# A change to a kernel

A Trainium2 kernel in raw Bass. Each change is traced through the code before it is run; then its result is given, and at the end why.

## The inputs

From the reference program:

~~~python
D_MODEL = 1024
BATCH = 1
SEQ = 1024
DEPTH = 1
DEC_BATCH = 8
DEC_SEQ = 8
PAST_LEN = 1024
PAGE_SIZE = 128
HEAD_DIM = 64
HEADS_PER_GROUP = 4
WINDOWS = (128, 512, 2048)
DILATIONS = (1, 4, 16)
N_GROUPS = len(WINDOWS)
N_ATTN_HEADS = N_GROUPS * HEADS_PER_GROUP
ATTN_WIDTH = N_ATTN_HEADS * HEAD_DIM
ATTN_OUT = HEADS_PER_GROUP * HEAD_DIM
ATTN_SCALE = HEAD_DIM ** -0.5
ROPE_THETA = 10000.0
CONV_WIDTH = 768
CONV_K = 3
IN_SPLITS = (ATTN_WIDTH, 2 * ATTN_WIDTH, 3 * ATTN_WIDTH,
             3 * ATTN_WIDTH + CONV_WIDTH, 3 * ATTN_WIDTH + 2 * CONV_WIDTH,
             3 * ATTN_WIDTH + 3 * CONV_WIDTH, 3 * ATTN_WIDTH + 3 * CONV_WIDTH + D_MODEL)
IN_WIDTH = 3 * ATTN_WIDTH + 3 * CONV_WIDTH + 2 * D_MODEL
N_KEYS = 128
N_EXPERTS = N_KEYS * N_KEYS
PEER_HEADS = 8
PEER_TOPK = 16
PEER_KEY_DIM = 256
PEER_BLOCK = 128
NORM_EPS = 1e-6
kernel_name = 'hybrid_dilated_swa_shortconv_peer_step'
_drawn_inputs = setup_inputs
def setup_inputs(seed: int = 0) -> dict:
    key = jax.random.key(seed)
    ks = iter(jax.random.split(key, 32))
    def nrm(shape, scale):
        return jax.random.normal(next(ks), shape, jnp.float32) * scale
    cache_len = [min(w, PAST_LEN) for w in WINDOWS]
    return {
        'x_prompt': nrm((BATCH, SEQ, D_MODEL), 1.0),
        'x_sample': nrm((DEC_BATCH, DEC_SEQ, D_MODEL), 1.0),
        'cache_kv0': nrm((DEPTH, DEC_BATCH, cache_len[0], 2, HEADS_PER_GROUP, HEAD_DIM), 1.0),
        'cache_kv1': nrm((DEPTH, DEC_BATCH, cache_len[1], 2, HEADS_PER_GROUP, HEAD_DIM), 1.0),
        'cache_kv2': nrm((DEPTH, DEC_BATCH, cache_len[2], 2, HEADS_PER_GROUP, HEAD_DIM), 1.0),
        'state_conv': nrm((DEPTH, DEC_BATCH, CONV_K - 1, CONV_WIDTH), 1.0),
        'c_prompt': nrm((BATCH, D_MODEL), 1.0),
        'c_sample': nrm((DEC_BATCH, D_MODEL), 1.0),
        'norm1_g': 1.0 + nrm((DEPTH, D_MODEL), 0.1),
        'norm2_g': 1.0 + nrm((DEPTH, D_MODEL), 0.1),
        'norm_f_g': 1.0 + nrm((D_MODEL,), 0.1),
        'w_ada': nrm((DEPTH, D_MODEL, 6 * D_MODEL), 0.5 * D_MODEL ** -0.5),
        'b_ada': nrm((DEPTH, 6 * D_MODEL), 0.02),
        'w_in': nrm((DEPTH, D_MODEL, IN_WIDTH), D_MODEL ** -0.5),
        'conv_w': nrm((DEPTH, CONV_K, CONV_WIDTH), CONV_K ** -0.5),
        'w_attn_o': nrm((DEPTH, ATTN_OUT, D_MODEL), ATTN_OUT ** -0.5),
        'w_conv_o': nrm((DEPTH, CONV_WIDTH, D_MODEL), CONV_WIDTH ** -0.5),
        'w_o': nrm((DEPTH, D_MODEL, D_MODEL), D_MODEL ** -0.5),
        'w_query': nrm((DEPTH, D_MODEL, PEER_HEADS * PEER_KEY_DIM), D_MODEL ** -0.5),
        'sub_keys': nrm((DEPTH, 2, N_KEYS, PEER_KEY_DIM // 2), (PEER_KEY_DIM // 2) ** -0.5),
        'expert_u': nrm((DEPTH, N_EXPERTS, D_MODEL), D_MODEL ** -0.5),
        'expert_v': nrm((DEPTH, N_EXPERTS, D_MODEL), PEER_HEADS ** -0.5),
    }
def setup_inputs(seed=0):
    import zlib
    import numpy as np
    out = dict(_drawn_inputs(seed))
    spreads = {}
    factors = {'cache_kv0': 4.717, 'cache_kv1': 4.689, 'cache_kv2': 6.475, 'norm2_g': 2.784}
    for name, (base, spread) in spreads.items():
        noise = np.random.default_rng([zlib.crc32(name.encode()), seed]).standard_normal(out[name].shape)
        drawn = base * np.exp(spread * noise) if base else spread * noise
        out[name] = __import__('jax').numpy.asarray(drawn.astype(out[name].dtype))
    for name, factor in factors.items():
        out[name] = (out[name] * factor).astype(out[name].dtype)
    return out
~~~

## The kernel

This version passes the check below. Parts that the changes do not touch are left out, as marked.

~~~python
from contextlib import ExitStack
import concourse.bass as bass
import numpy as np
from concourse import mybir
F32 = mybir.dt.float32
BF16 = mybir.dt.bfloat16
U32 = mybir.dt.uint32
ALU = mybir.AluOpType
ACT = mybir.ActivationFunctionType
AX = mybir.AxisListType.X
P = 128
D = 1024
DC = D // P
SEQ = 1024
NSEQ = 8
NEW = 8
NS = NSEQ * NEW
TOK = SEQ + NS
PT = SEQ // P
NT = PT + 1
PAST = 1024
HD = 64
# ... lines 23 to 28 left out
CW = 768
# ... lines 30 to 33 left out
C_Q, C_K, C_V, C_B = 0, AW, 2 * AW, 3 * AW
C_GA = 3 * AW + 3 * CW
C_GC = C_GA + D
HEADS = 8
KEYS = 128
TOPK = 16
# ... lines 40 to 42 left out
def rows_of(t):
    return P if t < PT else NS
# ... lines 45 to 92 left out
class Names:
# ... lines 94 to 100 left out
    def sb(self, name, shape, dt=F32):
        return self.ctx.enter_context(self.nc.sbuf_tensor(f"{self.name}_{name}", shape, dt))
    def ps(self, name, shape, dt=F32):
        return self.ctx.enter_context(self.nc.psum_tensor(f"{self.name}_{name}", shape, dt))
    def sem(self, name):
        self.used.append(self.nc.alloc_semaphore(f"{self.name}_{name}"))
        return self.used[-1]
    def sems(self, name, n):
        return [self.sem(f"{name}{i}") for i in range(n)]
def rep_rows(src, row0, rows, reps, stride, col, n):
    return bass.AP(src.tensor, src.offset + row0 * stride + col, [[stride, rows], [0, reps], [1, n]])
def ada(nc, io, keep):
    with ExitStack() as ctx:
        n = Names(nc, ctx, "ada")
        NQ = 1 + NSEQ
        W, NG, RING = 512, 6 * D // 512, 3
# ... lines 117 to 190 left out
def norm(nc, io, keep):
    with ExitStack() as ctx:
# ... lines 193 to 201 left out
        scaled, shifted, turned, kept = n.sem("scaled"), n.sem("shifted"), n.sem("turned"), n.sem("kept")
# ... lines 203 to 227 left out
        def _(act):
            act.wait_ge(eps_set, 1)
            for t in range(NT):
# ... lines 231 to 237 left out
                act.activation(rt[0:R, t:t + 1], ss[0:R, t:t + 1], ACT.Sqrt, bias=eps[0:R, :],
                               scale=1.0 / D).then_inc(rooted, 1)
# ... lines 240 to 268 left out
def qkv(nc, io, keep):
    with ExitStack() as ctx:
        n = Names(nc, ctx, "qkv")
        W, RING, ROT = 384, 3, 4
# ... lines 273 to 290 left out
        def store(eng, kv, t, j, a, b, src, sem):
            if t == PT:
                dst = io["kvs"][j][:, kv, a - j * 256:b - j * 256]
            else:
                first = (t * P) - (SEQ - CACHE_OUT[j])
                if first < 0:
                    return 0
                dst = io["kvp"][j][first:first + P, kv, a - j * 256:b - j * 256]
            eng.dma_start(dst, src).then_inc(sem, 16)
            return 1
        CACHE_OUT = tuple(min(x, SEQ) for x in WINDOWS)
# ... lines 302 to 318 left out
        def _(pool):
            for i in range(2 * NT, NR):
# ... lines 321 to 323 left out
                for j, a, b in heads(g):
                    at = a - (g % 2) * W
# ... lines 326 to 337 left out
        def _(pe):
            def turn(i):
                g, t = divmod(i, NT)
                R = rows_of(t)
                pe.wait_ge(rot_done, i + 1)
                if i >= 2:
                    pe.wait_ge(kept, i - 1)
                for j in range(3):
                    last = pe.transpose(psT[:, i % 2, j * P:j * P + R], rot[0:R, i % ROT, j * P:(j + 1) * P],
                                        keep["ident"][0:R, 0:R])
                last.then_inc(turned, 1)
# ... lines 349 to 391 left out
        def _(act):
            for i in range(NR):
# ... lines 394 to 398 left out
                dst = full[:, pr:pr + 3, t * P:(t + 1) * P] if t < PT else samp[:, pr:pr + 3, :]
                act.wait_ge(turned, i + 1)
                act.activation(dst, src, ACT.Copy).then_inc(kept, 1)
            for i in range(NR, NG * NT):
                g, t = divmod(i, NT)
                R = rows_of(t)
                at = (g - 4) * W
                dst = V[:, t, at:at + W] if t < PT else Vs[:, at:at + W]
                act.wait_ge(z_done, i + 1)
                act.activation(dst, psZ[0:R, i % 3, 0:W], ACT.Copy).then_inc(v_kept, 1)
def attend(nc, io, keep):
    with ExitStack() as ctx:
# ... lines 411 to 424 left out
        qT, kT, V, oT, ident = keep["qT"], keep["kT"], keep["V"], keep["oT"], keep["ident"]
        blocks = [key_blocks(it // SLOTS) for it in range(NI)]
        first = [0]
# ... lines 428 to 434 left out
        def _(pe):
            def scores(it):
                t, h = divmod(it, SLOTS)
                lane = HD * (h % 2)
                if it:
                    pe.wait_ge(expd, it)
                bl, at = blocks[it], 0
                while at < len(bl):
                    g, kb = bl[at]
                    run = 1
                    while at + run < len(bl) and bl[at + run][0] == g and (at + run) % 4:
                        run += 1
                    dst = psS[:, at * P:(at + run) * P]
                    m0 = mask_block(g, t, kb)
                    pe.matmul(dst, identb[:], mask[:, m0 * P:(m0 + run) * P], start=True, stop=False)
                    pair = 2 * g + h // 2
                    last = pe.matmul(dst, qT[lane:lane + HD, pair, t * P:(t + 1) * P],
                                     kT[lane:lane + HD, pair, kb * P:(kb + run) * P], start=False, stop=True)
                    at += run
                last.then_inc(scored, 1)
            def outputs(it):
# ... lines 456 to 459 left out
                def turn(j):
                    b = first[it] + j
                    if b >= 2:
                        pe.wait_ge(kept, b - 1)
                    for i in range(4 * j, min(4 * j + 4, len(bl))):
                        last = pe.transpose(psT[:, b % 2, (i % 4) * P:(i % 4 + 1) * P],
                                            prob[:, it % 2, i * P:(i + 1) * P], ident[:])
                    last.then_inc(turned, 1)
                def weigh(j):
                    b = first[it] + j
                    pe.wait_ge(kept, b + 1)
                    if it >= 2 and j == 0:
                        pe.wait_ge(scaled, it - 1)
                        if it % 2 and t and h == 1:
                            pe.wait_ge(o_kept, t)
                    for i in range(4 * j, min(4 * j + 4, len(bl))):
                        g, kb = bl[i]
                        last = pe.matmul(psO[:, it % 2, 0:HD], pT[:, b % TR, (i % 4) * P:(i % 4 + 1) * P],
                                         V[:, kb, (g * SLOTS + h) * HD:(g * SLOTS + h + 1) * HD],
                                         start=(i == 0), stop=(i == len(bl) - 1))
                    last.then_inc(summed, 1)
# ... lines 481 to 523 left out
        def _(act):
# ... lines 525 to 537 left out
            for it in range(NI):
# ... lines 539 to 545 left out
                act.activation(o[:, t % 2, h * HD:(h + 1) * HD], psO[:, it % 2, 0:HD], ACT.Copy,
                               scale=rden[:, it:it + 1]).then_inc(scaled, 1)
# ... lines 548 to 550 left out
def sampled(nc, io, keep):
    with ExitStack() as ctx:
        n = Names(nc, ctx, "smp")
        QB = 4
# ... lines 555 to 558 left out
        mask, S, pr = n.sb("mask", [P, SCOLS]), n.sb("S", [P, SCOLS]), n.sb("pr", [P, SCOLS])
# ... lines 560 to 562 left out
        k_in, v_in, mask_in = n.sems("k_loaded", 2), n.sems("v_loaded", QB), n.sem("mask_loaded")
# ... lines 564 to 569 left out
        qTs, kTs, Vs, oT, ident = keep["qTs"], keep["kTs"], keep["Vs"], keep["oT"], keep["ident"]
# ... lines 571 to 593 left out
        def _(pool):
            pool.memset(qz[:], 0.0).then_inc(q_clear, 1)
            pool.wait_ge(q_clear, 1)
            for r in range(2):
                if r:
                    pool.wait_ge(scored, 1)
                for g in range(GROUPS):
                    for b in range(QB):
                        for h in range(SLOTS):
                            lane, pair = HD * (h % 2), h // 2
                            at = b * 32 + h * NEW
# ... lines 605 to 612 left out
        def _(pe):
# ... lines 614 to 624 left out
            def scores(b):
                q, r = b % QB, b // QB
                pe.wait_ge(k_kept, NB6 * (b + 1))
                if q == 0:
                    pe.wait_ge(q_set, 48 * (r + 1))
                    if r:
                        pe.wait_ge(masked, 2)
                for pair in range(2):
                    for at, m, g in ((0, 4, 1), (4, 4, 2), (8, 1, 0)):
                        last = pe.matmul(psS[:, at * P:(at + m) * P], qz[:, g, q, pair, :],
                                         kTc[:, b % 2, pair, at * P:(at + m) * P],
                                         start=(q == 0 and pair == 0), stop=(q == QB - 1 and pair == 1))
                if q == QB - 1:
                    for g in range(GROUPS):
                        for q2 in range(QB):
                            for pair in range(2):
                                last = pe.matmul(psS[:, 3 * 512 + g * NS:3 * 512 + (g + 1) * NS],
                                                 qz[:, g, q2, pair, :], kTs[:, 2 * g + pair, :],
                                                 start=(q2 == 0 and pair == 0), stop=(q2 == QB - 1 and pair == 1))
                    last.then_inc(scored, 1)
                else:
                    last.then_inc(scored_part, 1)
            def outputs(r):
# ... lines 648 to 663 left out
                for q in range(QB):
                    pe.wait_ge(v_in[q], 64 * (r + 1))
                    for pair in range(2):
                        dst = psO[:, (2 * q + pair) * 32:(2 * q + pair + 1) * 32]
# ... lines 668 to 683 left out
        def _(dve):
            for r in range(2):
# ... lines 686 to 702 left out
                dve.tensor_tensor(S[:, SNEW:SCOLS], psS[:, 3 * 512:3 * 512 + GROUPS * NS], mask[:, SNEW:SCOLS],
                                  ALU.add).then_inc(masked, 1)
# ... lines 705 to 707 left out
                dve.tensor_scalar(nm[:, r:r + 1], mx[:, r:r + 1], -SCALE, None, ALU.mult).then_inc(negated, 1)
# ... lines 709 to 711 left out
                dve.tensor_scalar(pr[:], pr[:], rden[:, r:r + 1], None, ALU.mult).then_inc(normed, 1)
                for j in range(TB):
# ... lines 714 to 717 left out
                    else:
                        dve.tensor_copy(pT[:, 8, :], psT[:, j, 0:P]).then_inc(p_kept, 1)
                        dve.tensor_copy(pT[0:NS, 9:12, :].rearrange("p j c -> p (j c)"),
                                        psT[0:NS, j, P:4 * P]).then_inc(p_kept, 1)
                dve.wait_ge(summed, r + 1)
                for pair in range(2):
                    for e in range(2):
# ... lines 725 to 727 left out
                        at = SEQ + QB * r * NEW
                        dst = oT[lane:lane + HD, pair, at:at + QB * NEW].rearrange("p (q i) -> p q i", i=NEW)
                        dve.tensor_copy(dst, src).then_inc(o_kept, 1)
# ... lines 731 to 739 left out
def conv(nc, io, keep):
    with ExitStack() as ctx:
# ... lines 742 to 751 left out
        w_in, small_in = n.sems("w_loaded", 2), n.sem("state_loaded")
# ... lines 753 to 756 left out
        hT, zT, ident = keep["hT"], keep["zT"], keep["ident"]
# ... lines 758 to 760 left out
        def _(sp):
            for j in range(CT):
                if j >= 2:
                    sp.wait_ge(z_done, 3 * (j - 1))
                for s in range(3):
                    at = C_B + s * CW + j * P
                    sp.dma_start(w[:, j % 2, :, s, :], w_v[:, :, at:at + P]).then_inc(w_in[j % 2], 16)
# ... lines 768 to 799 left out
        def _(act):
            act.wait_ge(st_turned, 1)
            act.activation(stT[:].rearrange("p j c -> p (j c)"), psT[:, 0, 0:CT * RS], ACT.Copy).then_inc(st_kept, 1)
            for i in range(NI):
# ... lines 804 to 808 left out
                act.activation(cg[:, i % 2, 0:m], psZ[:, i % 2, 1, 0:m], ACT.Copy).then_inc(c_kept, 1)
            NTL = 2 + 2 * NSEQ
            act.wait_ge(t_turned, 1)
            act.activation(tailT[:, 0:512], psT[0:NTL, 0, :], ACT.Copy).then_inc(t_kept, 1)
            act.activation(tailT[:, 512:CW], psT[0:NTL, 1, 0:CW - 512], ACT.Copy).then_inc(t_kept, 1)
        @block.vector
        def _(dve):
# ... lines 816 to 819 left out
            for i in range(NI):
                j, s = divmod(i, 3)
                a, m = SEGS[s]
                if s < 2:
                    U = lambda d: up[:, j % 2, 2 + a - d:2 + a - d + m]
                    shape = lambda ap: ap
                else:
                    U = lambda d: us[:, j % 2, :, 2 - d:2 - d + NEW]
# ... lines 828 to 831 left out
                dve.tensor_tensor(U(0), shape(cg[:, i % 2, 0:m]), shape(psZ[:, i % 2, 2, 0:m]),
                                  ALU.mult).then_inc(u_done, 1)
# ... lines 834 to 837 left out
                dve.tensor_scalar(shape(y0[:, i % 2, 0:m]), U(2), stT[:, j, 2 * NSEQ:2 * NSEQ + 1], None,
                                  ALU.mult).then_inc(y_done, 1)
                dve.wait_ge(y_done, 3 * i + 1)
                dve.scalar_tensor_tensor(out=shape(y1[:, i % 2, 0:m]), in0=U(1), scalar=stT[:, j, 2 * NSEQ + 1:2 * NSEQ + 2],
                                         in1=shape(y0[:, i % 2, 0:m]), op0=ALU.mult, op1=ALU.add).then_inc(y_done, 1)
                dve.wait_ge(y_done, 3 * i + 2)
                dve.scalar_tensor_tensor(out=shape(y2[:, i % 2, 0:m]), in0=U(0), scalar=stT[:, j, 2 * NSEQ + 2:2 * NSEQ + 3],
                                         in1=shape(y1[:, i % 2, 0:m]), op0=ALU.mult, op1=ALU.add).then_inc(y_done, 1)
                dve.wait_ge(y_done, 3 * i + 3)
                dve.tensor_tensor(zT[:, j, a:a + m], y2[:, i % 2, 0:m], psZ[:, i % 2, 0, 0:m],
                                  ALU.mult).then_inc(gated, 1)
# ... lines 849 to 853 left out
def mix(nc, io, keep):
    with ExitStack() as ctx:
# ... lines 856 to 862 left out
        w_in = n.sems("w_loaded", 2)
        z_done, gates, weighed, mixed = n.sem("z"), n.sem("gates"), n.sem("weighed"), n.sem("mixed")
# ... lines 865 to 892 left out
        def _(act):
            for i in range(NI):
# ... lines 895 to 898 left out
                for q in range(2):
                    act.activation(sg[:, i % 2, q, 0:m], psZ[:, i % 2, 2 * q, 0:m], ACT.Sigmoid).then_inc(gates, 1)
        @block.vector
        def _(dve):
            for i in range(NI):
                j, s = divmod(i, 3)
                a, m = SEGS[s]
                dve.wait_ge(gates, 2 * (i + 1))
                if i >= 2:
                    dve.wait_ge(mixed, i - 1)
                for q in range(2):
                    dve.tensor_tensor(br[:, i % 2, q, 0:m], sg[:, i % 2, q, 0:m], psZ[:, i % 2, 2 * q + 1, 0:m],
                                      ALU.mult).then_inc(weighed, 1)
                dve.wait_ge(weighed, 2 * (i + 1))
                dve.tensor_tensor(mT[:, j, a:a + m], br[:, i % 2, 0, 0:m], br[:, i % 2, 1, 0:m],
                                  ALU.add).then_inc(mixed, 1)
def out(nc, io, keep):
    with ExitStack() as ctx:
        n = Names(nc, ctx, "out")
        w = n.sb("w", [P, DC, D])
        gate, x, y, x1 = n.sb("gate", [P, 2, D]), n.sb("x", [P, 2, D]), n.sb("y", [P, 2, D]), n.sb("x1", [P, 2, D])
        psM = n.ps("psM", [P, 2, D])
        w_in, x_in, rows_in = n.sems("w_loaded", 2), n.sems("x_loaded", 2), n.sem("rows_loaded")
        projected, gated, added, stored = n.sem("projected"), n.sem("gated"), n.sem("added"), n.sems("stored", 2)
# ... lines 923 to 938 left out
        def _(pool):
            for t in range(NT):
                R = rows_of(t)
# ... lines 942 to 946 left out
        def _(pe):
            for t in range(NT):
                R = rows_of(t)
# ... lines 950 to 959 left out
        def _(dve):
            dve.wait_ge(rows_in, 32)
            for t in range(NT):
                R = rows_of(t)
# ... lines 964 to 966 left out
                dve.tensor_tensor(y[0:R, t % 2, :], psM[0:R, t % 2, :], gate[0:R, t // PT, :],
                                  ALU.mult).then_inc(gated, 1)
# ... lines 969 to 972 left out
                dve.tensor_tensor(x1[0:R, t % 2, :], y[0:R, t % 2, :], x[0:R, t % 2, :], ALU.add).then_inc(added, 1)
def wait_apart(eng, sem, value, passed):
    eng.wait_ge(sem, value)
    if not isinstance(value, int):
        eng.sem_inc(passed, 1)
class Link:
    def __init__(self, eng, sem):
        self.eng, self.sem, self.n = eng, sem, 0
# ... lines 981 to 983 left out
    def wait(self):
        self.eng.wait_ge(self.sem, self.n)
    def restart(self):
        self.wait()
        self.eng.sem_clear(self.sem)
        self.n = 0
def peer(nc, io, keep):
# ... lines 991 to 1001 stand in the diff
        eps, ss, rt, rs, ssf, rtf, rsf = (small[:, i:i + 1] for i in range(7))
        qn, qT, sc, sc2 = (n.sb(x, [P, K2]) for x in ("qn", "qT", "sc", "sc2"))
        v12, i12 = n.sb("v12", [P, 2, TOPK]), n.sb("i12", [P, 2, TOPK], U32)
        cand, cand2 = n.sb("cand", [P, TOPK, TOPK]), n.sb("cand2", [P, TOPK, TOPK])
        best, pos, ab = n.sb("best", [P, TOPK]), n.sb("pos", [P, TOPK], U32), n.sb("ab", [P, 2, TOPK], U32)
# ... lines 1007 to 1018 stand in the diff
        sk_turned, eps_set = n.sem("sk_turned"), n.sem("eps_set")
        squared, rooted, scaled, shifted = n.sem("squared"), n.sem("rooted"), n.sem("scaled"), n.sem("shifted")
        turned, hT_kept = n.sem("turned"), n.sem("hT_kept")
        q_done, q_kept, qt_done, qt_kept = n.sem("q"), n.sem("q_kept"), n.sem("qt"), n.sem("qt_kept")
        s_done, s_kept = n.sem("s"), n.sem("s_kept")
# ... lines 1024 to 1031 stand in the diff
        ident = keep["ident"]
# ... lines 1033 to 1038 stand in the diff
                if after:
                    sp.wait_ge(scaled, t + 1)
                    sp.dma_start(xp[0:after, :], x1_rows(t + 1, after)).then_inc(xp_in, 16)
                if not isinstance(t, int) or t:
                    sp.wait_ge(y_done, t)
                    sp.dma_start(io["y_prompt"][bass.ds((t - 1) * P, P), :], y[:]).then_inc(stored, 16)
                sp.dma_start(xf[0:R, :], x1_rows(t, R)).then_inc(xf_in, 16)
# ... lines 1046 to 1056 left out
            with sp.Fori(1, PT - 1) as t:
                tile(t, P, P)
            sp.wait_ge(shifted, PT)
            load_rows(sp, io, gain, PT, 4 * D, row_in)
            load_rows(sp, io, shift, PT, 3 * D, row_in)
            tile(PT - 1, P, NS)
            sp.wait_ge(y_done, PT)
            load_rows(sp, io, gate2, PT, 5 * D, gate_in)
            tile(PT, NS)
            sp.wait_ge(y_done, NT)
            sp.dma_start(io["y_sample"], y[0:NS, :]).then_inc(stored, 16)
            sp.wait_ge(stored, 16 * NT)
        @block.gpsimd
# ... lines 1070 to 1090 stand in the diff
            with pool.Fori(1, S0 // 2) as q:
                step(2 * q, 0, P, P)
                step(2 * q + 1, 1, P, P)
            step(S0, 0, NS, P)
            step(S0 + 1, 1, NS, NS)
            with pool.Fori(S0 // 2 + 1, LAST // 2) as q:
                step(2 * q, 0, NS, NS)
                step(2 * q + 1, 1, NS, NS)
# ... lines 1099 to 1120 stand in the diff
                last.then_inc(s_done, 1)
            pe.wait_ge(const_in, 32)
            for i in range(2):
# ... lines 1124 to 1158 stand in the diff
                act.wait_ge(xp_in, 16 * (t + 1))
                act.activation(sq[0:R, :], xp[0:R, :], ACT.Square, accum_out=ss[0:R, :]).then_inc(squared, 1)
                act.wait_ge(squared, t + 1)
                act.activation(rt[0:R, :], ss[0:R, :], ACT.Sqrt, bias=eps[0:R, :], scale=1.0 / D).then_inc(rooted, 1)
                act.wait_ge(turned, t + 1)
                for i in range(2):
                    src = psT[:, i * 512:(i + 1) * 512].rearrange("p (c r) -> p c r", r=P)[:, :, 0:R]
                    act.activation(h2T[:, 4 * i:4 * i + 4, 0:R], src, ACT.Copy).then_inc(hT_kept, 1)
            def scores(j, R):
                act.wait_ge(q_done, j + 1)
                act.activation(qn[0:R, :], psQ[0:R, 0:KD], ACT.Copy).then_inc(q_kept, 1)
                act.wait_ge(qt_done, j + 1)
                src = psQT[:, 0:2 * P].rearrange("p (i r) -> p i r", r=P)[:, :, 0:R]
                act.activation(qT[:].rearrange("p (i r) -> p i r", r=P)[:, :, 0:R], src, ACT.Copy).then_inc(qt_kept, 1)
                act.wait_ge(s_done, j + 1)
                if not isinstance(j, int) or j:
                    act.wait_ge(best_neg, j)
                act.activation(sc[0:R, :], psS[0:R, 0:K2], ACT.Copy).then_inc(s_kept, 1)
            def gate(j, R):
                act.wait_ge(best_neg, j + 1)
                if not isinstance(j, int) or j:
                    act.wait_ge(gate_used, j)
                act.activation(eg[0:R, :], best[0:R, :], ACT.Exp, bias=nbest[0:R, :],
                               accum_out=dg[0:R, :]).then_inc(gate_exp, 1)
            def final(t, R):
                act.wait_ge(x2_done, t + 1)
                act.activation(sq[0:R, :], x2[0:R, :], ACT.Square, accum_out=ssf[0:R, :]).then_inc(f_squared, 1)
# ... lines 1186 to 1200 stand in the diff
                    final(t - 1, P)
            act.wait_ge(eps_set, 1)
            act.wait_ge(sk_turned, 1)
# ... lines 1204 to 1213 stand in the diff
            link = Link(dve, own)
            def prep(t, R):
                dve.wait_ge(row_in, 32 if R == P else 64)
                dve.wait_ge(rooted, t + 1)
                link(dve.reciprocal(rs[0:R, :], rt[0:R, :]))
                link.wait()
                dve.scalar_tensor_tensor(out=m[0:R, :], in0=xp[0:R, :], scalar=rs[0:R, :], in1=gain[0:R, :],
# ... lines 1221 to 1232 stand in the diff
                    link(dve.max_index(i12[0:R, i, 0:8], v12[0:R, i, 0:8], a))
                    link(dve.match_replace(b, v12[0:R, i, 0:8], a, LOW))
                halves(second)
                halves(lambda i, a, b: link(dve.max(v12[0:R, i, 8:16], b)))
                halves(lambda i, a, b: link(dve.max_index(i12[0:R, i, 8:16], v12[0:R, i, 8:16], b)))
                c, c2 = (x[0:R].rearrange("p a b -> p (a b)") for x in (cand, cand2))
                link(dve.tensor_tensor(cand[0:R], v12[0:R, 0, :].unsqueeze(2).broadcast_to([R, TOPK, TOPK]),
                                       v12[0:R, 1:2, :].broadcast_to([R, TOPK, TOPK]), ALU.add))
                link.wait()
                link(dve.max(best[0:R, 0:8], c))
                link.wait()
                link(dve.max_index(pos[0:R, 0:8], best[0:R, 0:8], c))
                link(dve.match_replace(c2, best[0:R, 0:8], c, LOW))
                link.wait()
                link(dve.max(best[0:R, 8:16], c2))
                link.wait()
                dve.tensor_scalar(nbest[0:R, :], best[0:R, 0:1], -1.0, None, ALU.mult).then_inc(best_neg, 1)
                link(dve.max_index(pos[0:R, 8:16], best[0:R, 8:16], c2))
                link.wait()
                link(dve.tensor_scalar(ab[0:R, 0, :], pos[0:R, :], 4, None, ALU.logical_shift_right))
                link(dve.tensor_scalar(ab[0:R, 1, :], pos[0:R, :], 15, None, ALU.bitwise_and))
                link.wait()
                shape = [R, 2, TOPK, TOPK]
                link(dve.tensor_tensor(eq[0:R], ab[0:R].unsqueeze(3).broadcast_to(shape),
                                       iota[0:R].unsqueeze(1).unsqueeze(1).broadcast_to(shape), ALU.is_equal))
                link.wait()
                link(dve.tensor_tensor(pick[0:R], eq[0:R], i12[0:R].unsqueeze(2).broadcast_to(shape), ALU.mult))
# ... lines 1260 to 1274 stand in the diff
                dve.wait_ge(xf_in, 16 * (t + 1))
                dve.tensor_tensor(x2[0:R, :], m[0:R, :], xf[0:R, :], ALU.add).then_inc(x2_done, 1)
                dve.wait_ge(f_rooted, t + 1)
                link(dve.reciprocal(rsf[0:R, :], rtf[0:R, :]))
                link.wait()
                if not isinstance(t, int) or t:
                    dve.wait_ge(stored, 16 * t)
                dve.scalar_tensor_tensor(out=y[0:R, :], in0=x2[0:R, :], scalar=rsf[0:R, :], in1=gainf[0:R, :],
                                         op0=ALU.mult, op1=ALU.mult).then_inc(y_done, 1)
            def dot(s, k, R):
# ... lines 1285 to 1300 stand in the diff
                link.wait()
                link(dve.tensor_scalar(g2[0:R, :], g1[0:R, :], 0.044715, 1.0, ALU.mult, ALU.add))
                link.wait()
                link(dve.tensor_tensor(g1[0:R, :], g2[0:R, :], a, ALU.mult))
                link.wait()
                dve.tensor_scalar(g3[0:R, :], g1[0:R, :], -50.0, None, ALU.max).then_inc(gelu_in, 1)
                dve.wait_ge(gelu_exp, s + 1)
                link(dve.tensor_scalar(g1[0:R, :], g4[0:R, :], 1.0, None, ALU.add))
                link.wait()
                link(dve.reciprocal(g2[0:R, :], g1[0:R, :]))
# ... lines 1311 to 1354 stand in the diff
        top = Names(nc, whole, "keep")
        keep = {"ident": top.sb("ident", [P, P])}
        ada(nc, io, keep)
        with ExitStack() as front:
# ... lines 1359 to 1362 left out
            with ExitStack() as heads:
                s = Names(nc, heads, "smp")
                keep["qTs"], keep["kTs"] = s.sb("qTs", [P, 6, NS]), s.sb("kTs", [P, 6, NS])
                keep["Vs"] = s.sb("Vs", [NS, AW])
# ... lines 1367 to 1382 left out
def kernel(x_prompt, x_sample, cache_kv0, cache_kv1, cache_kv2, state_conv, c_prompt, c_sample, norm1_g, norm2_g,
           norm_f_g, w_ada, b_ada, w_in, conv_w, w_attn_o, w_conv_o, w_o, w_query, sub_keys, expert_u, expert_v):
    import concourse.bacc as bacc
    from concourse.bass_utils import run_bass_kernel_spmd
    a = {
        "x_prompt": x_prompt[0], "x_sample": x_sample.reshape(NS, D), "state_conv": state_conv.reshape(2 * NSEQ, CW),
# ... lines 1389 to 1391 left out
        "sub_keys": sub_keys[0], "expert_u": expert_u[0], "expert_v": expert_v[0],
# ... lines 1393 to 1398 left out
    io = {k: nc.dram_tensor(f"in_{k}", v.shape, F32, kind="ExternalInput").ap() for k, v in a.items()}
    io["cache"] = [io[f"cache{g}"] for g in range(GROUPS)]
    outs = []
    def output(shape):
        outs.append(f"out_{len(outs)}")
        return nc.dram_tensor(outs[-1], shape, F32, kind="ExternalOutput").ap()
    io["y_prompt"], io["y_sample"] = output((SEQ, D)), output((NS, D))
    io["kvp"] = [output((min(w, SEQ), 2, SLOTS * HD)) for w in WINDOWS]
    io["conv_prompt"] = output((2, CW))
    io["kvs"] = [output((NS, 2, SLOTS * HD)) for _ in WINDOWS]
    io["conv_sample"] = output((2 * NSEQ, CW))
    io["mod"] = nc.dram_tensor("mod_rows", (1 + NSEQ, 6 * D), F32, kind="Internal").ap()
    io["x1"] = nc.dram_tensor("x_after_mixing", (TOK, D), F32, kind="Internal").ap()
# ... lines 1412 to 1416 left out
~~~

## The check

Each version is built for the chip and then run in the instruction-level simulator with its race detector on. The run must end, and the outputs must be finite and agree with the reference within bounds. A version can fail by a data race, a semaphore race, a deadlock, NaN or inf, wrong values, a read of memory that it has not written, or a refusal by the build. The simulator fills memory that was never written with NaN and refuses most reads of bytes that still belong to an earlier tile.

## Change 1, to the kernel above

~~~diff
--- before.py
+++ after.py
@@ -991,11 +991,12 @@
     with ExitStack() as ctx:
         n = Names(nc, ctx, "peer")
         U, K2 = 8, 2 * KEYS
+        V2, HALF = U // 2, TOPK // 2
         LAST = NT * HEADS
-        AHEAD = HEADS - 1
         wq, sk, skT = n.sb("wq", [P, DC, HEADS * KD]), n.sb("sk", [P, 2, P]), n.sb("skT", [P, 2, P])
         gain, shift, gate2, gainf = (n.sb(x, [P, D]) for x in ("gain", "shift", "gate2", "gainf"))
         xp, xf, m, h2n, h2 = (n.sb(x, [P, D]) for x in ("xp", "xf", "m", "h2n", "h2"))
+        diag = n.sb("diag", [P, HALF, P])
         sq, x2, acc, y = (n.sb(x, [P, D]) for x in ("sq", "x2", "acc", "y"))
         h2T = n.sb("h2T", [P, DC, P])
         small = n.sb("small", [P, 8])
@@ -1007,12 +1008,13 @@
         eq, pick, sel = (n.sb("eq", [P, 2, TOPK, TOPK]), n.sb("pick", [P, 2, TOPK, TOPK]), n.sb("sel", [P, 2, TOPK]))
         iota = n.sb("iota", [P, TOPK])
         nbest, eg, dg, rg = n.sb("nbest", [P, 1]), n.sb("eg", [P, TOPK]), n.sb("dg", [P, 1]), n.sb("rg", [P, 1])
-        found, gates = n.sb("found", [P, (HEADS + 1) * TOPK], U32), n.sb("gates", [P, HEADS * TOPK])
+        gates = n.sb("gates", [P, 2, TOPK])
         idx_u, idx_v = n.sb("idx_u", [P, 2, TOPK], U32), n.sb("idx_v", [P, 2, TOPK], U32)
         act_, g1, g2, g3, g4 = (n.sb(x, [P, TOPK]) for x in ("act", "g1", "g2", "g3", "g4"))
         coef = n.sb("coef", [P, 2, TOPK])
-        rows_u, rows_v = n.sb("rows_u", [P, U, D]), n.sb("rows_v", [P, U, D])
+        rows_u, rows_v = n.sb("rows_u", [P, U, D]), n.sb("rows_v", [P, 2, V2, D])
         psT = n.ps("psT", [P, DC * P])
+        psA = n.ps("psA", [P, D])
         psQ, psQT, psS = n.ps("psQ", [P, 512]), n.ps("psQT", [P, 512]), n.ps("psS", [P, 512])
         const_in, wq_in, row_in, gate_in = n.sem("const_loaded"), n.sem("wq_loaded"), n.sem("rows_loaded"), n.sem("gate_loaded")
         xp_in, xf_in, stored = n.sem("xp_loaded"), n.sem("xf_loaded"), n.sem("stored")
@@ -1024,8 +1026,9 @@
         pool_passed, pe_passed, dve_passed = n.sem("pool_passed"), n.sem("pe_passed"), n.sem("dve_passed")
         best_neg, gate_exp, gate_used = n.sem("best_neg"), n.sem("gate_exp"), n.sem("gate_used")
         u_named, v_named = n.sem("u_named"), n.sem("v_named")
-        u_in, v_in = n.sems("u_in", U), n.sems("v_in", U)
-        u_free, v_free = n.sem("u_free"), n.sem("v_free")
+        u_in, v_in = n.sems("u_in", U), [n.sems("v_even_in", V2), n.sems("v_odd_in", V2)]
+        u_free, v_even_free, v_odd_free = n.sem("u_free"), n.sem("v_even_free"), n.sem("v_odd_free")
+        coef_set, diag_set, acc_read = n.sem("coef_set"), n.sem("diag_set"), n.sem("acc_read")
         gelu_in, gelu_exp = n.sem("gelu_in"), n.sem("gelu_exp")
         x2_done, f_squared, f_rooted, y_done = n.sem("x2"), n.sem("f_squared"), n.sem("f_rooted"), n.sem("y_done")
         own = n.sem("own")
@@ -1033,6 +1036,32 @@
         block = ctx.enter_context(nc.Block())
         def x1_rows(t, R):
             return io["x1"][bass.ds(t * P, R), :]
+        def rows_before(t, kind):
+            if isinstance(t, int) and t == 0 and kind == 0:
+                return 0
+            return NS if isinstance(t, int) and t == PT and kind else P
+        def next_rows(t):
+            if isinstance(t, int) and t >= PT - 1:
+                return NS if t == PT - 1 else 0
+            return P
+        def rows_of_job(t, kind, ahead):
+            if kind + ahead >= HEADS:
+                return next_rows(t)
+            return rows_of(t) if isinstance(t, int) else P
+        def walk(eng, step):
+            def tile(t):
+                step(t, 0, 0, 0)
+                step(t, 1, 1, 1)
+                with eng.Fori(1, 3) as p:
+                    step(t, 2, 2 * p, 0)
+                    step(t, 3, 2 * p + 1, 1)
+                step(t, 6, 6, 0)
+                step(t, 7, 7, 1)
+            tile(0)
+            with eng.Fori(1, PT - 1) as t:
+                tile(t)
+            tile(PT - 1)
+            tile(PT)
         @block.sync
         def _(sp):
             def tile(t, R, after=None):
@@ -1070,21 +1099,26 @@
         def _(pool):
             pool.memset(eps, EPS).then_inc(eps_set, 1)
             passed = pool_passed
-            def rows(table, s, i, R, idx, dst, named, free, landed):
-                if i == 0:
-                    wait_apart(pool, named, s + 1, passed)
-                wait_apart(pool, free, TOPK * s + 4 * i + 4, passed)
-                for k in range(4 * i, 4 * i + 4):
-                    pool.indirect_dma_start(
-                        out=dst[0:R, k % U, :], out_offset=None, in_=table,
-                        in_offset=bass.IndirectOffsetOnAxis(ap=idx[0:R, k:k + 1], axis=0)
-                    ).then_inc(landed[k % U], 16)
+            def gather(table, idx, k, R, dst, landed):
+                pool.indirect_dma_start(
+                    out=dst, out_offset=None, in_=table,
+                    in_offset=bass.IndirectOffsetOnAxis(ap=idx[0:R, k:k + 1], axis=0)).then_inc(landed, 16)
             def step(s, b, RU, RV):
                 for i in range(TOPK // 4):
                     if RU:
-                        rows(io["expert_u"], s, i, RU, idx_u[:, b], rows_u, u_named, u_free, u_in)
+                        if i == 0:
+                            wait_apart(pool, u_named, s + 1, passed)
+                        wait_apart(pool, u_free, TOPK * s + 4 * i + 4, passed)
+                        for k in range(4 * i, 4 * i + 4):
+                            gather(io["expert_u"], idx_u[:, b], k, RU, rows_u[0:RU, k % U, :], u_in[k % U])
                     if RV:
-                        rows(io["expert_v"], s - 1, i, RV, idx_v[:, 1 - b], rows_v, v_named, v_free, v_in)
+                        if i == 0:
+                            wait_apart(pool, v_named, s, passed)
+                        wait_apart(pool, v_even_free, HALF * (s - 1) + 2 * i + 2, passed)
+                        wait_apart(pool, v_odd_free, HALF * (s - 1) + 2 * i + 2, passed)
+                        for k in range(4 * i, 4 * i + 4):
+                            gather(io["expert_v"], idx_v[:, 1 - b], k, RV,
+                                   rows_v[0:RV, k % 2, k // 2 % V2, :], v_in[k % 2][k // 2 % V2])
             S0 = PT * HEADS
             step(0, 0, P, 0)
             step(1, 1, P, P)
@@ -1099,22 +1133,24 @@
             step(LAST, 0, 0, NS)
         @block.tensor
         def _(pe):
+            def wait(sem, value):
+                wait_apart(pe, sem, value, pe_passed)
             def turn(t, R):
-                pe.wait_ge(shifted, t + 1)
+                wait(shifted, t + 1)
                 for k in range(DC):
                     last = pe.transpose(psT[:, k * P:k * P + R], h2n[0:R, k * P:(k + 1) * P], ident[0:R, 0:R])
                 last.then_inc(turned, 1)
             def query(j, h, R):
-                pe.wait_ge(s_kept, j + 1)
+                wait(s_kept, j + 1)
                 for k in range(DC):
                     last = pe.matmul(psQ[0:R, 0:KD], h2T[:, k, 0:R], wq[:, k, bass.ds(h * KD, KD)],
                                      start=(k == 0), stop=(k == DC - 1))
                 last.then_inc(q_done, 1)
-                pe.wait_ge(q_kept, j + 1)
+                wait(q_kept, j + 1)
                 for i in range(2):
                     last = pe.transpose(psQT[:, i * P:i * P + R], qn[0:R, i * P:(i + 1) * P], ident[0:R, 0:R])
                 last.then_inc(qt_done, 1)
-                pe.wait_ge(qt_kept, j + 1)
+                wait(qt_kept, j + 1)
                 for i in range(2):
                     last = pe.matmul(psS[0:R, i * KEYS:(i + 1) * KEYS], qT[:, i * P:i * P + R], skT[:, i, :],
                                      start=True, stop=True)
@@ -1124,35 +1160,39 @@
                 last = pe.transpose(psQ[:, i * P:(i + 1) * P], sk[:, i, :], ident[:])
             last.then_inc(sk_turned, 1)
             pe.wait_ge(wq_in, 32)
-            with pe.Fori(0, PT) as t:
-                turn(t, P)
-                wait_apart(pe, hT_kept, 2 * (t + 1), pe_passed)
-                with pe.Fori(0, HEADS) as h:
-                    query(t * HEADS + h, h, P)
-            turn(PT, NS)
-            pe.wait_ge(hT_kept, 2 * NT)
-            for h in range(HEADS):
-                query(PT * HEADS + h, h, NS)
-        def job_rows(t, h):
-            if isinstance(t, int) and t == PT:
-                return NS if h == 0 else None
-            return NS if isinstance(t, int) and t == PT - 1 and h else P
-        def next_rows(t):
-            if isinstance(t, int) and t >= PT - 1:
-                return NS if t == PT - 1 else None
-            return P
-        def walk(eng, step):
-            def tile(t):
-                step(t, 0, 0, 0)
-                step(t, 1, 1, 1)
-                with eng.Fori(1, HEADS // 2) as p:
-                    step(t, 2, 2 * p, 0)
-                    step(t, 3, 2 * p + 1, 1)
-            tile(0)
-            with eng.Fori(1, PT - 1) as t:
-                tile(t)
-            tile(PT - 1)
-            tile(PT)
+            def add_row(s, i, R, first):
+                wait(diag_set, HALF * s + i + 1)
+                wait(v_in[1][i % V2], 16 * (2 * s + i // V2 + 1))
+                for c in range(2):
+                    last = pe.matmul(psA[0:R, c * 512:(c + 1) * 512], diag[0:R, i, 0:R],
+                                     rows_v[0:R, 1, i % V2, c * 512:(c + 1) * 512],
+                                     start=(first and i == 0), stop=False, skip_group_check=True)
+                last.then_inc(v_odd_free, 1)
+            def step(t, kind, h, b):
+                s = t * HEADS + h
+                RV = rows_before(t, kind)
+                first = kind == 1
+                if first and not (isinstance(t, int) and t == 0):
+                    wait(acc_read, t)
+                for i in range(HALF // 2):
+                    if RV:
+                        add_row(s - 1, i, RV, first)
+                if kind == 6 and next_rows(t):
+                    turn(t + 1, next_rows(t))
+                    wait(hT_kept, 2 * (t + 2))
+                R = rows_of_job(t, kind, 2)
+                if R:
+                    query(s + 2, h + 2 if kind < 6 else kind - 6, R)
+                for i in range(HALF // 2, HALF):
+                    if RV:
+                        add_row(s - 1, i, RV, first)
+            turn(0, P)
+            pe.wait_ge(hT_kept, 2)
+            query(0, 0, P)
+            query(1, 1, P)
+            walk(pe, step)
+            for i in range(HALF):
+                add_row(LAST - 1, i, NS, False)
         @block.scalar
         def _(act):
             def prep(t, R):
@@ -1186,15 +1226,25 @@
                 act.wait_ge(f_squared, t + 1)
                 act.activation(rtf[0:R, :], ssf[0:R, :], ACT.Sqrt, bias=eps[0:R, :],
                                scale=1.0 / D).then_inc(f_rooted, 1)
+            def spread(s, b, R):
+                act.wait_ge(coef_set, s + 1)
+                for i in range(HALF):
+                    if i == 0 and not (isinstance(s, int) and s == 0):
+                        act.wait_ge(v_odd_free, V2 + HALF * s)
+                    act.activation(diag[0:R, i, 0:R], ident[0:R, 0:R], ACT.Copy,
+                                   scale=coef[0:R, b, 2 * i + 1:2 * i + 2]).then_inc(diag_set, 1)
             def step(t, kind, h, b):
                 s = t * HEADS + h
                 R = rows_of(t) if isinstance(t, int) else P
-                if job_rows(t, kind):
-                    gate(s + AHEAD, job_rows(t, kind))
-                if next_rows(t):
-                    if kind == 0:
-                        prep(t + 1, next_rows(t))
-                    scores(s + AHEAD + 1, next_rows(t))
+                RV, R1, R2 = rows_before(t, kind), rows_of_job(t, kind, 1), rows_of_job(t, kind, 2)
+                if RV:
+                    spread(s - 1, 1 - b, RV)
+                if R1:
+                    gate(s + 1, R1)
+                if kind == 6 and next_rows(t):
+                    prep(t + 1, next_rows(t))
+                if R2:
+                    scores(s + 2, R2)
                 act.wait_ge(gelu_in, s + 1)
                 act.activation(g4[0:R, :], g3[0:R, :], ACT.Exp, scale=-GELU).then_inc(gelu_exp, 1)
                 if kind == 0 and not (isinstance(t, int) and t == 0):
@@ -1204,10 +1254,10 @@
             act.activation(skT[:].rearrange("p i k -> p (i k)"), psQ[:, 0:2 * P], ACT.Copy).then_inc(s_kept, 1)
             prep(0, P)
             scores(0, P)
-            for j in range(AHEAD):
-                gate(j, P)
-                scores(j + 1, P)
+            gate(0, P)
+            scores(1, P)
             walk(act, step)
+            spread(LAST - 1, 1, NS)
             final(PT, NS)
         @block.vector
         def _(dve):
@@ -1221,12 +1271,11 @@
                                          op0=ALU.mult, op1=ALU.mult).then_inc(scaled, 1)
                 dve.wait_ge(scaled, t + 1)
                 dve.tensor_tensor(h2n[0:R, :], m[0:R, :], shift[0:R, :], ALU.add).then_inc(shifted, 1)
-            def experts(j, h, R):
+            def experts(j, b, R):
                 def halves(f):
                     for i in range(2):
                         f(i, sc[0:R, i * KEYS:(i + 1) * KEYS], sc2[0:R, i * KEYS:(i + 1) * KEYS])
                     link.wait()
-                place = HEADS if isinstance(h, int) and h == 0 else h
                 wait_apart(dve, s_kept, j + 2, dve_passed)
                 halves(lambda i, a, b: link(dve.max(v12[0:R, i, 0:8], a)))
                 def second(i, a, b):
@@ -1260,15 +1309,18 @@
                 link.wait()
                 link(dve.tensor_reduce(sel[0:R], pick[0:R], AX, ALU.add))
                 link.wait()
-                link(dve.scalar_tensor_tensor(out=found[0:R, bass.ds(place * TOPK, TOPK)], in0=sel[0:R, 0, :],
-                                              scalar=float(KEYS), in1=sel[0:R, 1, :], op0=ALU.mult, op1=ALU.add))
+                dve.scalar_tensor_tensor(out=idx_u[0:R, b, :], in0=sel[0:R, 0, :], scalar=float(KEYS),
+                                         in1=sel[0:R, 1, :], op0=ALU.mult, op1=ALU.add).then_inc(u_named, 1)
                 dve.wait_ge(gate_exp, j + 1)
                 link(dve.reciprocal(rg[0:R, :], dg[0:R, :]))
                 link.wait()
-                dve.tensor_scalar(gates[0:R, bass.ds(h * TOPK, TOPK)], eg[0:R, :], rg[0:R, :], None,
+                dve.tensor_scalar(gates[0:R, b, :], eg[0:R, :], rg[0:R, :], None,
                                   ALU.mult).then_inc(gate_used, 1)
             def final(t, R):
-                dve.wait_ge(v_free, U + TOPK * HEADS * (t + 1))
+                dve.wait_ge(v_even_free, V2 + HALF * HEADS * (t + 1))
+                dve.wait_ge(v_odd_free, V2 + HALF * HEADS * (t + 1))
+                dve.tensor_tensor(acc[0:R, :], acc[0:R, :], psA[0:R, :], ALU.add).then_inc(acc_read, 1)
+                dve.wait_ge(acc_read, t + 1)
                 dve.wait_ge(gate_in, 32 if R == P else 48)
                 link(dve.tensor_tensor(m[0:R, :], acc[0:R, :], gate2[0:R, :], ALU.mult))
                 link.wait()
@@ -1285,16 +1337,17 @@
                 dve.wait_ge(u_in[k % U], 16 * (2 * s + k // U + 1))
                 dve.tensor_tensor_reduce(rows_u[0:R, k % U, :], rows_u[0:R, k % U, :], h2[0:R, :], 1.0, 0.0, ALU.mult, ALU.add,
                                          act_[0:R, k:k + 1]).then_inc(u_free, 1)
-            def weigh(s, k, R, b, first):
-                dve.wait_ge(v_in[k % U], 16 * (2 * s + k // U + 1))
+            def add_row(s, i, R, b, first):
+                dve.wait_ge(v_in[0][i % V2], 16 * (2 * s + i // V2 + 1))
+                c = coef[0:R, b, 2 * i:2 * i + 1]
                 if first:
-                    dve.tensor_scalar(acc[0:R, :], rows_v[0:R, k % U, :], coef[0:R, b, k:k + 1], None,
-                                      ALU.mult).then_inc(v_free, 1)
+                    dve.tensor_scalar(acc[0:R, :], rows_v[0:R, 0, i % V2, :], c, None,
+                                      ALU.mult).then_inc(v_even_free, 1)
                     return
-                dve.wait_ge(v_free, U + TOPK * s + k)
-                dve.scalar_tensor_tensor(out=acc[0:R, :], in0=rows_v[0:R, k % U, :], scalar=coef[0:R, b, k:k + 1],
-                                         in1=acc[0:R, :], op0=ALU.mult, op1=ALU.add).then_inc(v_free, 1)
-            def coefs(s, h, R, b):
+                dve.wait_ge(v_even_free, V2 + HALF * s + i)
+                dve.scalar_tensor_tensor(out=acc[0:R, :], in0=rows_v[0:R, 0, i % V2, :], scalar=c,
+                                         in1=acc[0:R, :], op0=ALU.mult, op1=ALU.add).then_inc(v_even_free, 1)
+            def coefs(s, R, b):
                 a = act_[0:R, :]
                 dve.wait_ge(u_free, U + TOPK * (s + 1))
                 link(dve.tensor_tensor(g1[0:R, :], a, a, ALU.mult))
@@ -1311,44 +1364,43 @@
                 link.wait()
                 link(dve.tensor_tensor(g1[0:R, :], g2[0:R, :], a, ALU.mult))
                 link.wait()
-                link(dve.tensor_tensor(coef[0:R, b, :], g1[0:R, :], gates[0:R, bass.ds(h * TOPK, TOPK)], ALU.mult))
-                link.wait()
+                if not isinstance(s, int) or s >= 2:
+                    dve.wait_ge(diag_set, HALF * (s - 1))
+                dve.tensor_tensor(coef[0:R, b, :], g1[0:R, :], gates[0:R, b, :], ALU.mult).then_inc(coef_set, 1)
+                dve.wait_ge(coef_set, s + 1)
             def step(t, kind, h, b):
                 s = t * HEADS + h
                 at = isinstance(t, int)
                 R = rows_of(t) if at else P
-                RV = P if at and t == PT and kind == 0 else R
+                RV, R1 = rows_before(t, kind), rows_of_job(t, kind, 1)
                 if kind == 0:
                     dve.wait_ge(u_free, U + TOPK * s)
                     dve.wait_ge(shifted, t + 1)
                     link(dve.tensor_copy(h2[0:R, :], h2n[0:R, :]))
                 dve.wait_ge(u_named, s + 1)
-                dve.tensor_copy(idx_v[:, b, :], idx_u[:, b, :]).then_inc(v_named, 1)
-                dve.tensor_copy(idx_u[:, 1 - b, :], found[:, bass.ds((h + 1) * TOPK, TOPK)]).then_inc(u_named, 1)
+                dve.tensor_copy(idx_v[0:R, b, :], idx_u[0:R, b, :]).then_inc(v_named, 1)
+                dve.wait_ge(v_named, s + 1)
                 link.restart()
-                if job_rows(t, kind):
-                    hj = HEADS - 1 if kind == 0 else h - 1
-                    experts(s + AHEAD, hj, job_rows(t, kind))
-                if kind == 0 and next_rows(t):
+                if R1:
+                    experts(s + 1, 1 - b, R1)
+                if kind == 6 and next_rows(t):
                     prep(t + 1, next_rows(t))
                 for k in range(TOPK):
                     dot(s, k, R)
-                    if not (at and t == 0 and kind == 0):
-                        weigh(s - 1, k, RV, 1 - b, kind == 1 and k == 0)
-                coefs(s, h, R, b)
+                    if RV and k % 2 == 0:
+                        add_row(s - 1, k // 2, RV, 1 - b, kind == 1 and k == 0)
+                coefs(s, R, b)
                 if kind == 0 and not (at and t == 0):
                     final(t - 1, P)
             dve.memset(coef[:], 0.0).then_inc(u_free, U)
-            dve.memset(act_[:], 0.0).then_inc(v_free, U)
+            dve.memset(act_[:], 0.0).then_inc(v_even_free, V2)
+            dve.memset(g4[:], 0.0).then_inc(v_odd_free, V2)
             dve.wait_ge(const_in, 32)
             prep(0, P)
-            for j in range(AHEAD):
-                experts(j, j, P)
-            link.wait()
-            dve.tensor_copy(idx_u[:, 0, :], found[:, HEADS * TOPK:(HEADS + 1) * TOPK]).then_inc(u_named, 1)
+            experts(0, 0, P)
             walk(dve, step)
-            for k in range(TOPK):
-                weigh(LAST - 1, k, NS, 1, False)
+            for i in range(HALF):
+                add_row(LAST - 1, i, NS, 1, False)
             final(PT, NS)
 def layer(nc, io):
     with ExitStack() as whole:
~~~

### Trace

1. The diff, hunk by hunk.
 - Allocations: V2=4 and HALF=8. `diag` [P,8,128] is added, `found` is removed, `gates` becomes [P,2,16], `rows_v` becomes [P,2,4,D], and `psA` (two PSUM banks) is added.
 - Semaphores: `v_in` becomes an even and an odd list of four, `v_free` splits into `v_even_free` and `v_odd_free`, and `coef_set`, `diag_set`, `acc_read` are new.
 - Helpers: `rows_before`, `rows_of_job`, and a `walk` with kinds 0, 1, 2/3 looped, 6, 7.
 - Pool: V gathers wait on both free counts and write `rows_v[0:RV, k % 2, k // 2 % V2, :]`.
 - PE: `add_row` accumulates odd rows in `psA`; `turn` and `query` move into the walk.
 - ACT: `spread` writes `diag`; gate and scores run one and two jobs ahead.
 - DVE: `experts` writes `idx_u` directly, `add_row` handles even rows only, and `final` adds `psA`.

2. Space. Per partition, bytes: wq 65536, both row buffers 65536, sk and skT 2048, gain group 16384, xp group 20480, diag 4096, sq group 16384, h2T 4096, small 32, qn group 4096, v12/i12 256, cand pair 2048, best/pos/ab 256, eq/pick/sel 4224, iota 64, nbest/eg/dg/rg 76, gates 128, idx 256, act_ group 320, coef 128, ident 512. The sum is 206956, against about 208 KiB after the 16 KiB carveout on the Trainium skill's SBUF page, so it fits as far as the printed allocations show. PSUM uses 2+2+1+1+1 = 7 of 8 banks.

3. Walk and row counts. `Fori(1, 3)` gives h = 2,3,4,5, then 6 and 7, so eight jobs per tile. At t=8, kind 0, RV is P for job 63; kinds 1 to 7 give NS. Kind 6 with ahead 2 and kind 7 with ahead 1 take `next_rows`; kind 6 with ahead 1 stays in the tile. PE asks for `h + 2` up to 7 at kind 5, then 0 and 1. The counts agree.

4. V slots. Job s-1, i=0 waits for 8(s-1)+2 and i=1 for 8(s-1)+4; once job s-2 is consumed each count stands at 4+8(s-1). So k=0..7 can load before anything of job s-1 is used. For i=2 the wait 8(s-1)+6 means two rows consumed, exactly those whose slots are refilled. Each slot lands twice a job, matching `16 * (2 * s + i // V2 + 1)`.

5. Can PE, ACT, DVE and Pool wait in a ring? PE's four odd rows before `query` need k=1,3,5,7, which step 4 makes available without DVE. ACT's `spread(s-1)` needs `coef_set` s, set in the previous DVE step, and `v_odd_free` 4+8(s-1), reached by PE's previous second half. `query(s+2)` needs `s_kept` s+3: one for the sub-keys plus scores 0..s+1. DVE's `experts(s+1)` also needs s+3. At kind 6, ACT passes `gate(s+1)` before `prep`, while DVE supplies `best_neg` inside `experts` before its own `prep`. No cycle shows.

6. `psA`. Each 512-column matmul fills one bank, and both have `start` true at kind 1, i=0. `wait(acc_read, t)` precedes that restart. DVE reads after `v_odd_free` reaches 4+64(t+1), so all odd matmuls of the tile are complete. Bank sharing and accumulation are ordered; the add into `acc` is followed by `dve.wait_ge(acc_read, t + 1)`.

7. `diag` and `coef`. Spread of job s waits for `V2 + HALF * s`, which is every odd row of job s-1. `coefs(s)` waits for `diag_set` 8(s-1), covering job s-2's spread, before reusing `coef[b]`. Even-row reads of `coef[b]` were made by DVE in the preceding step with `v_even_free` chaining. For i=7 that last product is not explicitly waited on by a next row, but `coefs` comes a whole step later, after the following job's chained waits.

8. `v_odd_free` has two incrementers: DVE's memset (+4) and PE. Could PE's +1 meet a Pool wait meant for the memset? PE's first increment needs `v_in[1][0]`, whose gather waited for `v_odd_free` ≥ 2, only reachable through the memset. That orders them.

9. `idx_u`. `experts(s+1, 1-b)` overwrites the list of job s-1. All 16 U gathers of that job were waited for by `dve.wait_ge(u_in[k % U], ...)` in the dots of step s-1, and the copy to `idx_v` by `dve.wait_ge(v_named, s + 1)`. Closed by those lines.

10. `idx_v`. DVE step s runs `dve.tensor_copy(idx_v[0:R, b, :], idx_u[0:R, b, :])`. Its previous contents are job s-2's, read by Pool in step s-1 as `gather(io["expert_v"], idx_v[:, 1 - b], k, RV, ...)`. What makes DVE wait for those reads? The old `weigh` waited for all sixteen `v_in`; the new DVE `add_row` waits for `v_in[0]` only, that is k=0,2,...,14. The odd landings are waited for by PE.

11. Take s=2. Pool step 1 issues U k=12..15 of job 1, then V k=12,13,14,15 of job 0, so V k=15 is the last gather. DVE step 1 ends with U k=14, V k=14, U k=15, then `coefs(1)`. Landing of k=14 proves nothing about k=15, issued after it. The Trainium skill's DMA page also says DMAs through one queue are not ordered in completion.

12. Is there an indirect path? `coefs(1)` waits for `gelu_exp` 2. ACT reaches that Exp in step 1 after `scores(3)`... corrected: in step s=1 it is `scores(s + 2)` = `scores(3)`, needing PE's `query(3)`, issued after `add_row(0, 0..3)`. That proves k=1,3,5,7 landed. Rows i=4..7, hence k=9 to 15, follow the query. The `diag_set` wait is skipped at s=1, and later covers only spreads, which wait on older odd rows. `u_named` is DVE's own semaphore, and nobody waits on `pool_passed`.

13. Only kind 0's `final` waits for `v_odd_free`, once per tile and after that step's copy. It protects the copy of kind 1; at s=2 there is no such wait. Thus Pool's read of `idx_v[:, 0, 15]` for job 0 and DVE's overwrite with job 2's list are unordered, and the same recurs in most later steps. The normal timing may let Pool read first, so values may be right, but nothing orders the accesses.

14. Remaining places: `h2n` is rewritten at kind 6, after kind 0's `link.restart()` has waited for its copy; `h2T` is rewritten after `turned`, which follows all queries of the tile on PE, whose matmuls complete in order. The x1 loads still follow `scaled`. These close.

15. Weighing: space, counts, deadlock and `psA` hold. The split left the index list `idx_v` guarded by even landings only. The forecast is a data race first reachable at job 2, DVE's copy against Pool's last odd gather.

Verdict before the run: it fails with a data race (chance of passing: 22 in 100).

### Result

The version failed with a data race.

~~~text
RaceCondition: Single-core race (core 0)
WRITE(peer_idx_v) without proper synchronization with prior op READ(peer_idx_v) that updates peer_v_odd_in3 to 32, but this WRITE only waited on peer_v_odd_in3 >= 16.
Prior Instruction I-6861 :  PL DMACopy out=[dt.float32@peer_rows_v_set+7168:[[8192, 128], [1, 1024]]] in=[dt.float32@in_expert_v_set:[[1024, 16384], [1, 1024]], dt.uint32@peer_idx_v_set+15:[[32, 128], [1, 1]], R[Pool_last_index_6859]] queue=qPoolDynamic mode=Copy oob_is_err=True cce_op=AluOpType.bypass single_packet=False ant_dge_precooked=False  update:S[peer_v_odd_in3]+=16
Current Instruction I-11015 : DVE TensorCopy wait:S[peer_u_named]>=R[DVE_tmp_11012] out=[dt.uint32@peer_idx_v_set:[[32, 128], [1, 16]]] in=[dt.uint32@peer_idx_u_set:[[32, 128], [1, 16]]]  update:S[peer_v_named]++1
~~~

## Why change 1 failed

Another version passed the same check. Against the failing version:

~~~diff
--- before.py
+++ after.py
@@ -1338,6 +1338,8 @@
                 dve.tensor_tensor_reduce(rows_u[0:R, k % U, :], rows_u[0:R, k % U, :], h2[0:R, :], 1.0, 0.0, ALU.mult, ALU.add,
                                          act_[0:R, k:k + 1]).then_inc(u_free, 1)
             def add_row(s, i, R, b, first):
+                if i == 0:
+                    dve.wait_ge(coef_set, s + 1)
                 dve.wait_ge(v_in[0][i % V2], 16 * (2 * s + i // V2 + 1))
                 c = coef[0:R, b, 2 * i:2 * i + 1]
                 if first:
@@ -1367,7 +1369,6 @@
                 if not isinstance(s, int) or s >= 2:
                     dve.wait_ge(diag_set, HALF * (s - 1))
                 dve.tensor_tensor(coef[0:R, b, :], g1[0:R, :], gates[0:R, b, :], ALU.mult).then_inc(coef_set, 1)
-                dve.wait_ge(coef_set, s + 1)
             def step(t, kind, h, b):
                 s = t * HEADS + h
                 at = isinstance(t, int)
@@ -1377,12 +1378,13 @@
                     dve.wait_ge(u_free, U + TOPK * s)
                     dve.wait_ge(shifted, t + 1)
                     link(dve.tensor_copy(h2[0:R, :], h2n[0:R, :]))
-                dve.wait_ge(u_named, s + 1)
-                dve.tensor_copy(idx_v[0:R, b, :], idx_u[0:R, b, :]).then_inc(v_named, 1)
-                dve.wait_ge(v_named, s + 1)
                 link.restart()
                 if R1:
                     experts(s + 1, 1 - b, R1)
+                dve.wait_ge(u_named, s + 1)
+                if not isinstance(s, int) or s >= 2:
+                    dve.wait_ge(v_odd_free, V2 + HALF * (s - 1))
+                dve.tensor_copy(idx_v[0:R, b, :], idx_u[0:R, b, :]).then_inc(v_named, 1)
                 if kind == 6 and next_rows(t):
                     prep(t + 1, next_rows(t))
                 for k in range(TOPK):
~~~

The change left DVE's overwrite of `idx_v` without a wait for the odd V gathers. Step s writes `idx_v[0:R, b, :]` over job s-2's list. The removed `weigh` waited on every `v_in[k % U]`; the new `add_row` on DVE waits only on `v_in[0]`. PE waits on the odd landings, and no per-job wait brings PE's whole progress back to DVE.

The message's gather reads index 15 and writes row offset 7168 = 4096 + 3·1024, odd slot 3. Its update to 32 = 16·2 is job 0's k=15. The copy is at offset 0, so b=0, and its register wait places it in the `Fori` body: likely s=2. DVE's known value 16 is k=7's landing, likely learned through `gelu_exp`, `scores(3)` and `query(3)`, which follows `add_row` i=0..3 on PE.

The repair's `dve.wait_ge(v_odd_free, V2 + HALF * (s - 1))` removes it: at s=2 it asks for 12, all eight odd rows of job 0, each matmul having waited for its landing. That cures the missing order.

The deciding rule comes from the code and the message; the DMA skill page adds that only the full completion increment means that all of a DMA's data has landed. Chip effect: not run. The order is truly missing.

The trace in hindsight. Steps 10 to 13 decided it, naming the same gather, the same copy and job 2; step 12's k=1,3,5,7 gives exactly the message's 16. Two side remarks are false. Step 3, "up to 7 at kind 5": there is no kind 5; `h + 2` reaches 7 at kind 3 with h = 5. Step 7, "not explicitly waited on by a next row": the following job's `add_row` i=0 waits `V2 + HALF * s + i`, which includes that i=7; where `first` returns early, i=1 waits for it. Neither touches the finding. The byte sum 206956 and the 7 PSUM banks recount correctly. The result settles that no indirect path brings the second odd landing to DVE. No deciding step rests on left-out lines.

To carry over. When a change moves part of a consumer's work to another engine, list every buffer that the old landing waits also protected, index lists included, and check that the engine rewriting them still waits for all the DMAs that read them.
